# A change to a kernel

A Trainium2 kernel in raw Bass. Each change is traced through the code before it is run; then its result is given, and at the end why.

## The inputs

From the reference program:

~~~python
D_MODEL = 1024
BATCH = 1
SEQ = 256
DEPTH = 1
N_META = 16
CONV_WIDTH = 3
D_CONV = D_MODEL
CONV_GROUPS = 16
SB_HEAD_DIM = 64
SB_HEADS = 16
D_ATTN = SB_HEADS * SB_HEAD_DIM
N_BRANCH = 2
D_IN = 3 * D_CONV + 3 * D_ATTN + N_BRANCH * D_MODEL
D_FF = 2816
Q_BLOCK = 128
RMS_EPS = 1e-6
DEPTH_2 = 2
SSD_WIDTH = D_MODEL
SSD_HEAD_DIM = 64
SSD_HEADS = SSD_WIDTH // SSD_HEAD_DIM
SSD_GROUPS = 2
SSD_HEADS_PER_GROUP = SSD_HEADS // SSD_GROUPS
SSD_STATE = 64
SSD_CONV = 4
SSD_CHUNK = 128
SSD_CONV_DIM = SSD_WIDTH + 2 * SSD_GROUPS * SSD_STATE
GLA_HEADS = 8
GLA_VALUE_WIDTH = D_MODEL
GLA_KEY_WIDTH = D_MODEL // 2
GLA_HEAD_K = GLA_KEY_WIDTH // GLA_HEADS
GLA_HEAD_V = GLA_VALUE_WIDTH // GLA_HEADS
GLA_GATE_RANK = 16
GLA_GATE_NORMALIZER = 16.0
GLA_CHUNK = 64
EVEN_SPLITS = (SSD_WIDTH, SSD_CONV_DIM, SSD_HEADS, GLA_KEY_WIDTH, GLA_KEY_WIDTH, GLA_VALUE_WIDTH, GLA_GATE_RANK, GLA_VALUE_WIDTH)
EVEN_IN_WIDTH = sum(EVEN_SPLITS)
MOBA_HEADS = 16
MOBA_HEAD_DIM = 64
def setup_inputs(seed=0):
    out = dict(first_inputs(seed))
    for name, value in second_inputs(seed + 1).items():
        if name != "x":
            out[name + "_2"] = value
    return out
def setup_inputs(seed=0):
    import zlib
    import numpy as np
    out = dict(_drawn_inputs(seed))
    spreads = {}
    factors = {'b_gate': 7.532,
     'even_norm_2': 3.858,
     'even_conv_b_2': 6.131,
     'even_ssd_norm_2': 7.505,
     'even_gate_b_2': 5.795,
     'even_gla_norm_2': 8.0,
     'odd_norm_2': 8.0,
     'final_norm_2': 20.306,
     'even_d_skip_2': 22.345}
    for name, (base, spread) in spreads.items():
        noise = np.random.default_rng([zlib.crc32(name.encode()), seed]).standard_normal(out[name].shape)
        drawn = base * np.exp(spread * noise) if base else spread * noise
        out[name] = jnp.asarray(drawn.astype(out[name].dtype))
    for name, factor in factors.items():
        out[name] = (out[name] * factor).astype(out[name].dtype)
    return out
~~~

## The kernel

This version passes the check below. Parts that the changes do not touch are left out, as marked.

~~~python
from contextlib import ExitStack
import numpy as np
import concourse.bass as bass
from concourse import mybir
F32 = mybir.dt.float32
F32R = mybir.dt.float32r
I32 = mybir.dt.int32
ALU = mybir.AluOpType
ACT = mybir.ActivationFunctionType
AX_X = mybir.AxisListType.X
P = 128
D = 1024
KT = D // P
META = 16
L = 256
T = META + L
TA = META - 2
TC = TA - 2
NA = T - TA
# ... lines 20 to 23 left out
E_Z, E_XS, E_B, E_C, E_DT, E_Q, E_K, E_V, E_LR, E_G = 0, 1024, 2048, 2176, 2304, 2320, 2832, 3344, 4368, 4384
# ... lines 25 to 29 left out
def tiles_of_stream():
    out = []
    def w(stage, i, name, col, k=KT, k0=0):
        out.append((stage, i, [(name, kt, col) for kt in range(k0, k0 + k)], 1))
# ... lines 34 to 40 left out
        w("q", i, "w_in", 3072 + i * P)
        w("c", i, "w_in", 1024 + i * P)
        w("h", i, "w_in", 2048 + i * P)
        w("b", i, "w_in", i * P)
    for i in range(0, KT, 2):
        for j in (i, i + 1):
            w("gc", j, "w_in", 6144 + j * P)
            w("ga", j, "w_in", 7168 + j * P)
            w("pc", j, "w_proj_conv", j * P)
        for j in (i, i + 1):
            w("pa", j, "w_proj_attn", j * P)
    for i in range(KT):
        w("wo", i, "w_out", i * P)
    for i in range(FT):
        w("fu", i, "w_up_gate", i * P)
        w("fg", i, "w_up_gate", FF + i * P)
    for i in range(KT):
        w("fd", i, "w_down", i * P, FT)
# ... lines 59 to 73 stand in the diff
        w("eo1", i, "even_w_out_2", i * P)
    for i in range(KT):
        w("eo2", i, "even_w_out_2", i * P, k0=KT)
    for i in range(KT):
        w("mk", i, "odd_w_in_2", 1024 + i * P)
    for i in range(2):
        x("mv", i, "odd_w_in_2", 2048 + i * 512, 2, 4)
    for i in range(KT + MZ_LAG):
        if i < KT:
            w("mq", i, "odd_w_in_2", i * P)
        if i >= MZ_LAG:
            w("mz", i - MZ_LAG, "odd_w_in_2", 3072 + (i - MZ_LAG) * P)
    for i in range(KT):
        w("mo", i, "odd_w_out_2", i * P)
    return out
BPC = 8
CW = BPC * P
STREAM = tiles_of_stream()
FIRST_BLOCK, FIRST_OUT = {}, {}
_b = _o = 0
for _s, _i, _blocks, _n in STREAM:
    FIRST_BLOCK[_s, _i], FIRST_OUT[_s, _i] = _b, _o
    _b += len(_blocks)
    _o += _n
NBLOCKS, NOUTS = _b, _o
NCHUNKS = NBLOCKS // BPC
assert NCHUNKS * BPC == NBLOCKS
BLOCKS_OF = {(s, i): len(b) for s, i, b, n in STREAM}
OUTS_OF = {(s, i): n for s, i, b, n in STREAM}
PARAMS = {}
NPARAM = 0
for _name, _n in (("g_pre_mix", 8), ("g_post_mix", 8), ("g_pre_ffn", 8), ("g_post_ffn", 8), ("even_norm", 8),
                  ("ssd_norm", 8), ("odd_norm", 8), ("final_norm", 8), ("conv_mix", 24), ("b_gate", 16),
                  ("conv_ffn", 3 * FT), ("even_conv", 40), ("even_conv_b", 10), ("d_skip", 8), ("gate_b", 4),
                  ("gla_norm", 1), ("dt_bias", 1), ("a_log", 1)):
    PARAMS[_name] = NPARAM
# ... lines 110 to 116 stand in the diff
        _at = len(BANK_OF)
        _b = OTHER_BANKS[_s, _i][_o] if (_s, _i) in OTHER_BANKS else _at % 4
        EARLIER.append(max((m for m in range(_at) if BANK_OF[m] == _b), default=None))
        BANK_OF.append(_b)
def build(nc, xT, params, weights, masks, gate_w2, out, scratch):
    with ExitStack() as ctx:
        def sb(name, cols, dt=F32):
            return ctx.enter_context(nc.sbuf_tensor(name, [P, cols], dt))
        sems = {}
        def S(name):
            if name not in sems:
                sems[name] = ctx.enter_context(nc.semaphore(name))
            return sems[name]
        raw = sb("raw_weights", RAW * CW)
        whi = sb("weights_hi", RING * CW, F32R)
        wlo = sb("weights_lo", RING * CW, F32R)
        xhi_t = sb("x_hi", KT * T, F32R)
        xlo_t = sb("x_lo", KT * T, F32R)
# ... lines 135 to 144 left out
        arena = sb("arena", ARENA)
# ... lines 146 to 150 left out
        xhi, xlo, H = v3(xhi_t[:], KT), v3(xlo_t[:], KT), v3(h_t[:], KT)
# ... lines 152 to 194 left out
        fu = A4(2, NA)
# ... lines 196 to 207 left out
        zs = A5(2, L)
        gs = A5(4, L)
# ... lines 210 to 228 left out
        eg = A10(2, L)
# ... lines 230 to 257 left out
            def sig(self, ins, name, k=1):
                ins.then_inc(S(name), k)
                self.n[name] = self.n.get(name, 0) + k
                self.last = (name, self.n[name])
                return ins
            def step(self, ins):
                return self.sig(ins, self.own)
            def settle(self):
                if self.last:
                    self.eng.wait_ge(S(self.last[0]), self.last[1])
# ... lines 268 to 272 left out
        for s_, i_, b_, n_ in STREAM:
            f = FIRST_BLOCK[s_, i_]
            for j in range(len(b_)):
                if (f + j) % BPC == BPC - 1:
                    if j == len(b_) - 1:
                        freed[(f + j) // BPC] = ("out_ready", FIRST_OUT[s_, i_] + n_)
                    elif n_ > 1:
                        parts += 1
                        freed[(f + j) // BPC] = ("chunk_read", parts)
                    else:
                        parts += 1
                        freed[(f + j) // BPC] = ("chunk_read", parts)
        def chunk_of(tile):
            f = FIRST_BLOCK[tile]
            return [c for c in range(f // BPC, (f + BLOCKS_OF[tile]) // BPC + 1)
                    if f <= c * BPC + BPC - 1 < f + BLOCKS_OF[tile]]
        taken = {}
        cnt = {}
        for s_, i_, b_, n_ in STREAM:
            name = {"gc": "gate_raw", "ga": "gate_raw", "pc": "conv_merged", "pa": "att_merged", "wo": "mout_ready",
                    "fd": "mout_ready", "fu": "u_ready", "fg": "ffn_y", "es": "small_ready", "ez": "z_half",
                    "eg": "z_half", "ev": "v_taken", "eb": "conv_in",
                    "ec": "conv_in", "ex": "conv_in", "eo1": "eo1_taken", "eo2": "h_ready", "mo": "h_ready", "mz": "mz_half"}.get(s_, "out_taken")
            for o in range(n_):
                if name == "h_ready" and s_ == "eo2" and i_ == 0:
# ... lines 298 to 304 stand in the diff
        @block.sync
        def _(sp_):
            half = CW // 2
            cuts = (0, 2 * T, 4 * T, KT * T)
            def load_x(n):
                sp_.dma_start(h_t[:, cuts[n]:cuts[n + 1]], xT[:, cuts[n]:cuts[n + 1]]).then_inc(S(f"load_x{n}"), 16)
            load_x(0)
            sp_.dma_start(raw[:, 0:half], weights[0, :, 0:half]).then_inc(S("load_half"), 16)
            load_x(1)
            sp_.dma_start(raw[:, half:CW], weights[0, :, half:CW]).then_inc(S("raw0"), 16)
            load_x(2)
            for c in range(1, NCHUNKS):
                if c == RAW:
                    sp_.dma_start(msk[:], masks).then_inc(S("load_masks"), 16)
                if c >= RAW:
                    sp_.wait_ge(S("lo_ready"), c - RAW + 1)
                s = c % RAW
                sp_.dma_start(raw[:, s * CW:(s + 1) * CW], weights[c]).then_inc(S(f"raw{s}"), 16)
# ... lines 323 to 327 left out
        def _(pool):
# ... lines 329 to 371 left out
            def gla_products(p):
# ... lines 373 to 380 left out
                for e in range(2):
                    rows = slice(64 * e, 64 * e + 64)
                    g.settle()
                    g.step(nc.gpsimd.tensor_tensor(qg[rows, k, e, :], eg[rows, k, :], e_q[rows, k, :], ALU.mult))
# ... lines 385 to 415 left out
        def _(act):
# ... lines 417 to 434 left out
            def feed(tile):
                for _ in chunk_of(tile):
                    split_hi()
# ... lines 438 to 444 left out
            def inverse_rms(dst, width, total, nth, src=None, cols=None):
                act.wait_ge(S("sums_ready"), nth)
                src = bank(SSB)[:, 0:width] if src is None else src
                a.step(A(dst, src, ACT.Ln, scale=1.0 / total, bias=epsb))
                a.settle()
                a.sig(A(dst, dst, ACT.Exp, scale=-0.5), "rms_ready")
# ... lines 451 to 513 left out
            for i in range(0, KT, 2):
                for j in (i, i + 1):
                    for k, s_ in enumerate(("gc", "ga")):
                        if (s_, j) != ("gc", 0):
                            feed((s_, j))
# ... lines 519 to 543 left out
            feed(("fu", 0))
            feed(("fg", 0))
            inverse_rms(rinv[:, TA:T], NA, D, 3)
            for i in range(FT):
                if i > 1:
                    feed(("fu", i))
                act.wait_ge(S("u_ready"), i + 1)
                a.sig(A(fcv[:, i % 2, :], fu[:, i % 2, 0:L], ACT.Copy, scale=pcol("conv_ffn", i)), "tap_ready")
                if i == 0:
                    feed(("fu", 1))
                elif i > 1:
                    feed(("fg", i))
# ... lines 556 to 558 left out
                if i == 0:
                    feed(("fg", 1))
# ... lines 561 to 568 left out
            feed(("eb", 0))
            inverse_rms(rinv[:, META:T], L, D, 5)
            def tap(tile, ct, dst):
                n = CONVS.index(tile)
                act.wait_ge(S("conv_in"), n + 1)
                a.sig(A(dst, scr2[:, n % 2, 0:L], ACT.Identity, scale=pcol("even_conv", ct),
                        bias=pcol("even_conv_b", ct)), "conv_tap")
            def gate_logs(n):
# ... lines 577 to 579 left out
                for k in range(2):
                    b_ = bank(4)[:, L * k:L * k + L]
                    a.step(A(gtmp[:, k, :], b_, ACT.Abs, bias=pcol("gate_b", 2 * n + k), scale=-1.0))
                for k in range(2):
                    b_ = bank(4)[:, L * k:L * k + L]
                    a.step(A(grel[:, k, :], b_, ACT.Relu, bias=pcol("gate_b", 2 * n + k), scale=-1.0))
# ... lines 586 to 589 left out
            def half_tanh(tile, src):
                if tile in CONVS:
                    act.wait_ge(S("xconv"), CONVS.index(tile) + 1)
                else:
                    act.wait_ge(S("z_half"), taken[FIRST_OUT[tile]][1])
                a.sig(A(th[:, HALF[tile] % 2, :], src, ACT.Tanh), "z_tanh")
            def spread(u):
                act.dma_start(bc, scratch[2 * u:2 * u + 2, :].rearrange("(o h) t -> o h t", o=1)
                              .partition_broadcast(P)).then_inc(S("spread"), 16)
            act.wait_ge(S("small_ready"), 1)
            a.step(A(small1[0:16, :], sm[0:16, :], ACT.Abs, bias=pcol("dt_bias")[0:16]))
            a.step(A(small2[0:16, :], sm[0:16, :], ACT.Relu, bias=pcol("dt_bias")[0:16]))
            a.step(A(acol[0:16, 0:1], pcol("a_log")[0:16], ACT.Exp))
            act.wait_ge(S("act_step"), a.n["act_step"] - 2)
            a.step(A(small1[0:16, :], small1[0:16, :], ACT.Exp, scale=-1.0))
            a.settle()
            a.sig(A(small1[0:16, :], small1[0:16, :], ACT.Ln, bias=one[0:16]), "dt_ln")
            feed(("ec", 0))
            tap(("eb", 0), 8, bT)
            gate_logs(0)
            act.wait_ge(S("acs_ready"), 1)
            act.dma_start(scratch, acs[0:16, :]).then_inc(S("bc_out"), 16)
# ... lines 612 to 631 stand in the diff
                need(act, "y_ready", u - 1)
                for h in (2 * u, 2 * u + 1):
                    for t in range(2):
                        w_ = slice(0, L) if t == 0 else slice(L, CC)
                        a.step(A(dec[:, h % 4, w_], bc[:, h % 2, P * t:L], ACT.Relu,
                                 bias=tkc[:, t, LR_ROW + h:LR_ROW + h + 1], scale=-1.0))
                done = a.n["act_step"]
                for n, h in enumerate((2 * u, 2 * u + 1)):
                    act.wait_ge(S("act_step"), done - 2 + 2 * n)
                    a.sig(A(dec[:, h % 4, :], dec[:, h % 4, :], ACT.Exp, scale=-1.0), "decay_exp")
                if u + 1 < KT:
                    spread(u + 1)
            def take_values(p):
                need(act, "gla_o", p - 1)
                for o in range(2):
                    n = FIRST_OUT["ev", p] + o
                    act.wait_ge(S("out_ready"), n + 1)
                    a.sig(A(vb[:, p % 2, o, :], bank(BANK_OF[n])[:, 0:L], ACT.Copy, scale=rcol[:, o:o + 1]), "v_taken")
# ... lines 650 to 658 left out
            def gla_exps(p):
# ... lines 660 to 667 left out
                a.sig(A(eg[:, k, :], gcs[:, p, :], ACT.Exp, scale=-1.0 / 16), "gla_exp")
# ... lines 669 to 676 left out
                a.step(A(orv, bank(4), ACT.Ln, scale=1.0 / P, bias=epsb))
                a.settle()
                a.sig(A(orv, orv, ACT.Exp, scale=-0.5), "gla_rms")
            def gla_high(p):
                for h in (2 * p, 2 * p + 1):
                    act.wait_ge(S("gla_og"), h + 1)
                    a.sig(A(ehi[:, KT + h, :], gs[:, h % 4, :], ACT.Copy), "go_hi")
            feed(("ev", 0))
            decays(0)
            for p in range(4):
                u = 2 * p
                if p:
                    feed(("eq", p))
                    feed(("ek", p))
                    gla_squares(p - 1)
                gla_exps(p)
                if p:
                    feed(("ev", p))
# ... lines 695 to 705 stand in the diff
                ssd_high(u)
                if p < 3:
                    feed(("ex", u + 2))
                    tap(("ex", u + 2), u + 2, xs[:, u + 2, :])
                    half_tanh(("ex", u + 2), xs[:, u + 2, :])
                if p == 0:
                    gate_logs(1)
                feed(("ez", u + 1))
                half_tanh(("ez", u + 1), zs[:, 1, :])
                if p < 3:
                    decays(u + 2)
                feed(("eg", u + 1))
                half_tanh(("eg", u + 1), gs[:, (u + 1) % 4, :])
                ssd_high(u + 1)
                if p < 3:
                    feed(("ex", u + 3))
                    tap(("ex", u + 3), u + 3, xs[:, u + 3, :])
                    half_tanh(("ex", u + 3), xs[:, u + 3, :])
# ... lines 724 to 741 left out
            def soft_exp(j):
                for h in (2 * j, 2 * j + 1):
                    act.wait_ge(S("m_max"), h + 1)
                    q, s_ = h % 4, mst[:, h % 4, :]
                    a.step(A(pr[:, q, 0:P], pr[:, q, 0:P], ACT.Exp, scale=-1.0, bias=s_[:, 0:1],
                             accum_out=s_[:, 2:3]))
                    a.sig(A(pr[:, q, P:CC], pr[:, q, P:CC], ACT.Exp, scale=-1.0, bias=s_[:, 1:2],
                            accum_out=s_[:, 3:4]), "m_exp")
# ... lines 750 to 786 left out
        def _(dve):
            d = Steps(dve, "dve_step")
            V = nc.vector
            nxt = [0]
            TT, STT, TS = V.tensor_tensor, V.scalar_tensor_tensor, V.tensor_scalar
# ... lines 792 to 800 left out
            def feed(tile):
                for _ in chunk_of(tile):
                    split_lo()
            def result(tile, o=0, width=NA):
                n = FIRST_OUT[tile] + o
                dve.wait_ge(S("out_ready"), n + 1)
                return bank(BANK_OF[n])[:, 0:width]
            def x_low_of(kt, gain, t0, base):
                dve.wait_ge(S("x_hi"), base + kt + 1)
                d.sig(STT(out=xlo[:, kt, t0:T], in0=H[:, kt, t0:T], scalar=pcol(gain, kt),
# ... lines 811 to 838 left out
            for i in range(KT):
                r = result(("k", i), 0, T)
# ... lines 841 to 849 left out
            for i in range(2):
# ... lines 851 to 853 left out
                for o in range(3):
                    n = P if o < 2 else T - L
                    r = result(("v", i), o, 512)
# ... lines 857 to 859 left out
            def fail(h):
# ... lines 861 to 863 left out
                d.step(STT(out=fz[:, h % 2, :], in0=bank(4 + h % 2)[:, 0:ZC], scalar=0.0, in1=sp[:, h % 2, :],
# ... lines 865 to 867 left out
            def log_weight(h):
                dve.wait_ge(S("loga_ready"), h + 1)
                d.settle()
                d.sig(STT(out=fz[:, h % 2, :], in0=bank(4 + h % 2)[:, 0:ZC], scalar=0.0, in1=mask("stick_neg"),
# ... lines 872 to 880 left out
            for p in range(KT):
                r = result(("q", p), 0, NA)
                need(dve, "z_ready", p - 1)
                d.sig(STT(out=qpair[:, p % 2, TA:T], in0=r, scalar=0.125, in1=rinv[:, TA:T],
# ... lines 885 to 890 left out
                r = result(("c", p), 0, T - TC)
# ... lines 892 to 894 left out
                r = result(("h", p), 0, T - TC)
# ... lines 896 to 906 left out
                for j in (1, 2):
                    d.settle()
                    d.step(STT(out=c_, in0=ch[:, TC + j:T - 2 + j], scalar=pcol("conv_mix", KT * j + p), in1=c_,
# ... lines 910 to 912 left out
                r = result(("b", p), 0, NA)
# ... lines 914 to 921 left out
            def gate_raw(s, i, j):
                r = result((s, i), 0, NA)
# ... lines 924 to 926 left out
            def conv_branch(i):
                r = result(("pc", i), 0, NA)
# ... lines 929 to 935 left out
            for i in range(0, KT, 2):
# ... lines 937 to 943 left out
                for j in (i, i + 1):
                    r = result(("pa", j), 0, NA)
# ... lines 946 to 956 left out
            def out_tiles(stage, t0, base):
                for i in range(KT):
                    for _ in chunk_of((stage, i))[:-1]:
                        split_lo()
                    r = result((stage, i), 0, T - t0)
# ... lines 962 to 966 left out
            def post_norm(nth, gain_post, gain_pre, base, t0):
                dve.wait_ge(S("rms_ready"), nth)
                d.settle()
                def low(kt):
                    dve.wait_ge(S("x_hi"), base + kt + 1)
                    d.sig(STT(out=xlo[:, kt, t0:T], in0=H[:, kt, t0:T], scalar=pcol(gain_pre, kt),
                              in1=xhi[:, kt, t0:T].bitcast(F32), op0=ALU.mult, op1=ALU.subtract), "x_split")
                for kt in range(KT):
                    m = mout[:, kt, t0:T]
                    d.sig(STT(out=m, in0=m, scalar=pcol(gain_post, kt), in1=rpost[:, t0:T], op0=ALU.mult, op1=ALU.mult),
# ... lines 977 to 988 left out
            feed(("fu", 0))
            feed(("fg", 0))
            dve.wait_ge(S("rms_ready"), 3)
            for i in range(FT):
                u, c_ = fu[:, i % 2, :], fcv[:, i % 2, :]
                r = result(("fu", i), 0, NA)
# ... lines 995 to 997 left out
                if i != 1:
                    feed(("fu", max(i, 1)))
                dve.wait_ge(S("tap_ready"), i + 1)
                for j in (1, 2):
                    d.settle()
                    ins = STT(out=c_, in0=u[:, j:L + j], scalar=pcol("conv_ffn", FT * j + i), in1=c_,
                              op0=ALU.mult, op1=ALU.add)
                    d.sig(ins, "u_conv") if j == 2 else d.step(ins)
                r = result(("fg", i), 0, L)
# ... lines 1007 to 1009 left out
                if i != 1:
                    feed(("fg", max(i, 1)))
# ... lines 1012 to 1019 left out
            feed(("eb", 0))
            dve.wait_ge(S("rms_ready"), 5)
            rL = rinv[:, META:T]
            r = result(("es", 0), 0, L)
            d.sig(TT(sm, r, rL, ALU.mult), "small_ready")
            def conv_in(tile):
                r = result(tile, 0, L)
                d.settle()
                d.sig(TT(scr2[:, CONVS.index(tile) % 2, 3:3 + L], r, rL, ALU.mult), "conv_in")
            def conv_rest(tile, ct, dst):
                n = CONVS.index(tile)
                dve.wait_ge(S("conv_tap"), n + 1)
                for j in (1, 2, 3):
                    d.settle()
                    ins = STT(out=dst, in0=scr2[:, n % 2, j:L + j], scalar=pcol("even_conv", 10 * j + ct), in1=dst,
                              op0=ALU.mult, op1=ALU.add)
                    d.sig(ins, "xconv") if j == 3 else d.step(ins)
            def convolve(tile, ct, dst):
                conv_in(tile)
                feed(tile)
                conv_rest(tile, ct, dst)
            def z_full(tile, dst, src=None, name="dve_step", rows=slice(0, P)):
                src = dst if src is None else src
# ... lines 1043 to 1048 stand in the diff
                    d.sig(V.tensor_tensor_scan(gcs[:, 2 * n + k, :], mask("restart"), gtmp[:, k, :], 0.0, ALU.mult,
                                               ALU.add), "decay_sum")
            conv_in(("eb", 0))
            conv_in(("ec", 0))
            dve.wait_ge(S("dt_ln"), 1)
            d.step(TT(scans[0:16, :], small2[0:16, :], small1[0:16, :], ALU.add))
            d.step(TS(acol[0:16, 1:2], acol[0:16, 0:1], -1.0, None, ALU.mult))
            d.settle()
            d.step(TS(small2[0:16, :], scans[0:16, :], acol[0:16, 1:2], None, ALU.mult))
            d.settle()
            d.sig(V.tensor_tensor_scan(acs[0:16, :], mask("ones")[0:16, 0:L], small2[0:16, :], 0.0, ALU.mult, ALU.add),
                  "acs_ready")
            d.settle()
            d.sig(V.tensor_copy(scans[LR_ROW:LR_ROW + 16, :], acs[0:16, :]), "scans_ready")
            feed(("ec", 0))
# ... lines 1064 to 1077 stand in the diff
                need(dve, "gla_qk", p - 1)
                d.sig(STT(out=e_q[:, p % 2, :], in0=r, scalar=0.125, in1=rL, op0=ALU.mult, op1=ALU.mult), "out_taken")
            def take_keys(p):
                r = result(("ek", p), 0, L)
                d.sig(TT(e_k[:, p % 2, :], r, rL, ALU.mult), "out_taken")
            take_queries(0)
# ... lines 1084 to 1099 stand in the diff
                dtv = tkc[:, :, 2 * u:2 * u + 2].unsqueeze(3).to_broadcast([P, 2, 2, 64])
                d.sig(TT(xd.rearrange("p t (h c) -> p t h c", c=64),
                         bank(5)[:, 0:L].rearrange("p (t h c) -> p t h c", t=2, c=64), dtv, ALU.mult), "xd_ready")
            def ssd_y(u):
                dve.wait_ge(S("y_ready"), u + 1)
                d.sig(STT(out=xs[:, u, :], in0=xs[:, u, :], scalar=pcol("d_skip", u), in1=bank(5)[:, 0:L],
                          op0=ALU.mult, op1=ALU.add), "ssd_y")
            def gate_y(u):
                d.settle()
                d.sig(TT(xs[:, u, :], xs[:, u, :], zs[:, u % 2, :], ALU.mult), "yz_ready")
            def ssd_low(u):
                dve.wait_ge(S("ye_hi"), u + 1)
                d.sig(STT(out=elo[:, u, :], in0=xs[:, u, :], scalar=pcol("ssd_norm", u),
                          in1=ehi[:, u, :].bitcast(F32), op0=ALU.mult, op1=ALU.subtract), "ye_split")
            def gla_scores(p):
                dve.wait_ge(S("sc_ready"), p + 1)
                for t in range(2):
                    ins = V.copy_predicated(sc[:, t, :], mask("chunk").bitcast(I32), bank(6)[:, L * t:L * t + L])
                    d.sig(ins, "sc_taken") if t else d.step(ins)
            def gla_states(p):
# ... lines 1120 to 1122 left out
                for n in (1, 2):
                    d.settle()
                    ins = STT(out=st[:, n, :], in0=st[:, n - 1, :], scalar=eg[:, p % 2, 64 * n + 63:64 * n + 64],
                              in1=kv[n], op0=ALU.mult, op1=ALU.add)
                    d.sig(ins, "st_ready") if n == 2 else d.step(ins)
            def gla_norm(p):
                dve.wait_ge(S("gla_rms"), p + 1)
                for hh in range(2):
                    w_ = slice(L * hh, L * hh + L)
                    ins = STT(out=orv[:, w_], in0=bank(6)[:, w_], scalar=pcol("gla_norm"), in1=orv[:, w_],
# ... lines 1133 to 1135 left out
                for hh in range(2):
                    g_ = gs[:, (2 * p + hh) % 4, :]
                    d.sig(TT(g_, g_, orv[:, L * hh:L * hh + L], ALU.mult), "gla_og")
            def gla_low(p):
                for h in (2 * p, 2 * p + 1):
                    dve.wait_ge(S("go_hi"), h + 1)
                    d.sig(TT(elo[:, KT + h, :], gs[:, h % 4, :], ehi[:, KT + h, :].bitcast(F32), ALU.subtract),
                          "go_split")
            dve.wait_ge(S("tkc_ready"), 1)
            for p in range(4):
                u = 2 * p
                if p:
                    take_queries(p)
                    gla_states(p - 1)
                    feed(("eq", p))
                    z_full(("ex", u + 1), xs[:, u + 1, :], name="xsilu")
                    ssd_args(u)
                    take_keys(p)
                    feed(("ek", p))
                else:
                    ssd_args(0)
# ... lines 1157 to 1180 stand in the diff
                    conv_rest(("ex", u + 2), u + 2, xs[:, u + 2, :])
                z_half(("ez", u + 1), zs[:, 1, :])
                feed(("ez", u + 1))
                ssd_low(u)
                if p < 3:
                    z_full(("ex", u + 2), xs[:, u + 2, :], name="xsilu")
                z_half(("eg", u + 1), gs[:, (u + 1) % 4, :])
                ssd_y(u + 1)
                if p:
                    gla_scores(p)
                feed(("eg", u + 1))
                z_full(("ez", u + 1), zs[:, 1, :])
                gate_y(u + 1)
                z_full(("eg", u + 1), gs[:, (u + 1) % 4, :])
                ssd_low(u + 1)
                if p == 0:
                    decay_sums(1)
                    gla_scores(0)
                if p < 3:
                    convolve(("ex", u + 3), u + 3, xs[:, u + 3, :])
            gla_states(3)
            def residual(stage, then):
                for i in range(KT):
                    r = result((stage, i), 0, L)
# ... lines 1205 to 1212 left out
            for i in range(KT):
                r = result(("eo1", i), 0, L)
                t_ = zs[:, i % 2, :]
# ... lines 1216 to 1227 left out
            for i in range(KT):
                r = result(("mk", i), 0, L)
                d.sig(TT(mkT[:, i, :], r, rL, ALU.mult), "out_taken")
# ... lines 1231 to 1235 left out
            for i in range(2):
# ... lines 1237 to 1239 left out
                for o in range(2):
                    r = result(("mv", i), o, 512)
                    d.sig(TS(mval[:, o, 512 * i:512 * i + 512], r, rcol[:, o:o + 1], None, ALU.mult), "out_taken")
                split_lo()
            def scores_max(j):
                dve.wait_ge(S("s_ready"), j + 1)
                for h in (2 * j, 2 * j + 1):
                    s_, t_ = pr[:, h % 4, :], mst[:, h % 4, :]
                    b_ = bank(4 + 2 * (j % 2) + h % 2)
                    for t in range(2):
                        w_ = slice(0, P) if t == 0 else slice(P, CC)
                        ins = V.tensor_tensor_reduce(out=s_[:, w_], in0=b_[:, w_], in1=mask("causal_neg")[:, w_],
# ... lines 1252 to 1254 left out
            def normalise(j):
# ... lines 1256 to 1260 left out
                for h in (2 * j, 2 * j + 1):
                    s_, t_ = pr[:, h % 4, :], mst[:, h % 4, :]
                    for t in range(2):
                        w_ = slice(0, P) if t == 0 else slice(P, CC)
                        ins = TS(s_[:, w_], s_[:, w_], t_[:, 6 + t:7 + t], None, ALU.mult)
# ... lines 1266 to 1273 left out
            for i in range(KT + 1):
                if i >= 1:
                    scores_max(i - 1)
                if i < KT:
                    r = result(("mq", i), 0, L)
                    need(dve, "s_ready", i - 1)
                    d.sig(STT(out=mqp[:, i % 2, :], in0=r, scalar=0.125, in1=rL, op0=ALU.mult, op1=ALU.mult),
# ... lines 1281 to 1286 left out
                if i >= MZ_LAG:
                    j = i - MZ_LAG
                    r = result(("mz", j), 0, L)
                    d.settle()
                    d.sig(STT(out=mz[:, j % 2, :], in0=r, scalar=0.5, in1=rL, op0=ALU.mult, op1=ALU.mult), "mz_half")
# ... lines 1292 to 1294 left out
                if i >= MZ_LAG:
                    dve.wait_ge(S("mz_tanh"), j + 1)
                    d.step(STT(out=mzs[:, j % 4, :], in0=mzs[:, j % 4, :], scalar=1.0, in1=mz[:, j % 2, :],
# ... lines 1298 to 1304 left out
            d.sig(STT(out=mout[:, KT - 1, 0:L], in0=H[:, KT - 1, META:T], scalar=pcol("final_norm", KT - 1), in1=rL,
                      op0=ALU.mult, op1=ALU.mult), "final")
            for i in range(KT - 1):
                d.sig(TT(mout[:, i, 0:L], mout[:, i, 0:L], rL, ALU.mult), "final")
        @block.tensor
        def _(pe):
# ... lines 1311 to 1317 left out
            def project(tile, hi, lo, a, b, ready=None, toks=None):
                f, nb, no = FIRST_BLOCK[tile], BLOCKS_OF[tile], FIRST_OUT[tile]
                for o in range(OUTS_OF[tile]):
                    bank_free(no + o)
                step = 1 if toks is None else nb // KT
                for j in range(0, nb, step):
                    c, kt = (f + j) // BPC, j // step
                    at = (c % RING) * CW + ((f + j) % BPC) * P
                    if c == 0 and j == 0:
                        pe.wait_ge(S("lo_half"), 1)
                    elif c == 0 and j == BPC // 2:
                        pe.wait_ge(S("lo_ready"), 1)
                    elif (f + j) % BPC == 0 or j == 0:
                        pe.wait_ge(S("lo_ready"), c + 1)
                    if ready is not None:
                        ready(kt)
                    first, last = j == 0, j + step >= nb
                    outs = [None] if toks is None else toks
                    for o, tok in enumerate(outs):
                        for n, (w_, x_) in enumerate(((whi, hi), (whi, lo), (wlo, hi))):
                            wt = w_[:, at:at + step * P]
                            s0, s1 = first and n == 0, last and n == 2
                            if tok is None:
                                ins = mm(bank(BANK_OF[no])[:, 0:b - a], wt, x_[:, kt, a:b], start=s0, stop=s1)
                            else:
                                t0, t1 = tok
                                ins = mm(bank(BANK_OF[no + o])[0:t1 - t0, 0:step * P], x_[:, kt, t0:t1], wt,
                                         start=s0, stop=s1)
                        if last:
                            ins.then_inc(S("out_ready"), 1)
                    if (f + j + step) % BPC == 0 and not last:
                        ins.then_inc(S("chunk_read"), 1)
            def project_together(tiles, hi, lo, spans, ready, after=None):
                for tile in tiles:
                    bank_free(FIRST_OUT[tile])
                for kt in range(KT):
                    ready(kt)
                    for tile, (a, b) in zip(tiles, spans):
# ... lines 1356 to 1361 left out
                        for n, (w_, x_) in enumerate(((whi, hi), (whi, lo), (wlo, hi))):
# ... lines 1363 to 1380 left out
            def rinv_by_token(starts, nth):
                pe.wait_ge(S("rms_ready"), nth)
                for n, (t0, t1) in enumerate(starts):
# ... lines 1384 to 1386 left out
            toksL = [(META, META + P), (META + P, T)]
# ... lines 1388 to 1398 left out
            for i in range(2):
                project(("v", i), xhi, xlo, 0, T, toks=toks3)
            def scores(p):
                pe.wait_ge(S("out_taken"), Q_TAKEN[p])
                need(pe, "loga_taken", 2 * p)
                for n, (c0, k0, t0) in enumerate(SEG):
# ... lines 1405 to 1421 left out
            def attend(p):
                pe.wait_ge(S("a_ready"), 2 * p + 2)
                need(pe, "att_split", p - 1)
                for n, (c0, k0, t0) in enumerate(SEG):
# ... lines 1426 to 1473 left out
            rest_of_sum(KT, TA)
            stay_busy(9)
            project_together([("fu", 0), ("fg", 0), ("fu", 1)], xhi, xlo, [(TA, T), (META, T), (TA, T)], x_ready(KT))
            project(("fg", 1), xhi, xlo, META, T, lambda kt: total(2, TA) if kt == 3 else None)
            for i in range(2, FT):
                project(("fu", i), xhi, xlo, TA, T)
                project(("fg", i), xhi, xlo, META, T)
            for i in range(KT):
                project(("fd", i), fhi, flo, 0, L,
                        (lambda kt: pe.wait_ge(S("ffn_split"), kt + 1)) if i == 0 else
                        (lambda kt: most_of_sum(2, META) if kt == FT - 2 else None) if i == KT - 1 else None)
            rest_of_sum(3 * KT, META)
            stay_busy(9)
            project_together([("es", 0), ("eb", 0), ("ec", 0)], xhi, xlo, [(META, T)] * 3, x_ready(2 * KT))
            def low_ranks(n):
                for k in range(2):
                    i = 2 * n + k
# ... lines 1491 to 1500 stand in the diff
            for t in range(2):
# ... lines 1502 to 1508 stand in the diff
                for t in range(2):
# ... lines 1510 to 1515 stand in the diff
                for t in range(2):
                    ins = tr(bank(5)[:, P * t:P * t + P], xs[:, u, P * t:P * t + P], ident)
                ins.then_inc(S("xT_ready"), 1)
            def ssd_heads(u):
                pe.wait_ge(S("xd_ready"), u + 1)
                for h in (2 * u, 2 * u + 1):
                    pe.wait_ge(S("m_ready"), h + 1)
                    rows = slice(64 * (h % 2), 64 * (h % 2) + 64)
                    for t in range(2):
                        ins = mm(bank(5)[rows, P * t:L], xd[:, t, rows], dec[:, h % 4, (0, L)[t]:(L, CC)[t]],
                                 start=t == 0, stop=t == 1, skip_group_check=True)
                ins.then_inc(S("y_ready"), 1)
            def ssd_sums():
                pe.wait_ge(S("sum_part"), KT - 1)
                mm(bank(SSB)[:, 0:L], ones, sqacc, start=True, stop=True).then_inc(S("sums_ready"), 1)
            def turn_keys(p):
                pe.wait_ge(S("gla_kl"), p + 1)
# ... lines 1533 to 1561 left out
                        mm(ob[:, e, P * t:P * t + P], vb[:, p % 2, t, P * e:P * e + P], sc[:, t, P * e:P * e + P],
                           start=t == 0 and e == 0, stop=False, skip_group_check=True)
                for n in (1, 2, 3):
                    ins = mm(ob[:, :, 64 * n:64 * n + 64], st[:, n - 1, :], qg[:, p % 2, :, 64 * n:64 * n + 64],
                             start=False, stop=n == 3, skip_group_check=True)
                ins.then_inc(S("gla_o"), 1)
            def gla_sums(p):
                pe.wait_ge(S("gla_sq"), p + 1)
                mm(bank(4), ones, osq, start=True, stop=True).then_inc(S("gla_sums"), 1)
            pe.wait_ge(S("tkc_ready"), 1)
            for p in range(4):
                u = 2 * p
                if p:
                    project(("eq", p), xhi, xlo, META, T)
                    turn_x(u)
                    gla_kv(p - 1)
                    project(("ek", p), xhi, xlo, META, T)
                    gla_out(p - 1)
# ... lines 1580 to 1600 stand in the diff
                gla_scores(p)
                if p < 3:
                    project(("ex", u + 3), xhi, xlo, META, T)
            def last_scan(kt):
                if kt == 2:
                    gla_kv(3)
                if kt == 5:
                    gla_out(3)
            project_together([("eo1", i) for i in range(3)], ehi, elo, [(0, L)] * 3,
                             lambda kt: pe.wait_ge(S("ye_split"), kt + 1), last_scan)
            gla_sums(3)
            project(("eo1", 3), ehi, elo, 0, L)
            ssd_sums()
            for i in range(4, KT):
                project(("eo1", i), ehi, elo, 0, L)
            for i in range(KT):
                project(("eo2", i), ehi[:, KT:], elo[:, KT:], 0, L,
                        (lambda kt: pe.wait_ge(S("go_split"), kt + 1)) if i == 0 else None)
# ... lines 1619 to 1623 left out
            rinv_by_token(toksL, 7).then_inc(S("rinv_T"), 1)
            for i in range(2):
                project(("mv", i), xhi, xlo, META, T, toks=toksL)
# ... lines 1627 to 1644 left out
            def m_attend(j):
                pe.wait_ge(S("p_taken"), 2 * j + 2)
                b_ = bank(4 + 2 * (j % 2))
                for t, (c0, c1) in enumerate(((0, L), (L, CC))):
                    for e in range(2):
                        h, rows = 2 * j + e, slice(64 * e, 64 * e + 64)
                        ins = mm(b_[rows, P * t:L], mval[:, t, 64 * h:64 * h + 64], prT[:, e, c0:c1],
# ... lines 1652 to 1707 left out
def kernel(**inputs):
# ... lines 1709 to 1711 left out
    mats = {k: f[k][0] for k in ("w_in", "w_proj_conv", "w_proj_attn", "w_out", "w_up_gate", "w_down", "even_w_in_2",
                                 "even_w_out_2", "odd_w_in_2", "odd_w_out_2")}
    small = np.zeros((D, P), np.float32)
    small[:, 0:16] = mats["even_w_in_2"][:, E_DT:E_DT + 16]
    small[:, LR_ROW:LR_ROW + 16] = mats["even_w_in_2"][:, E_LR:E_LR + 16]
# ... lines 1717 to 1719 left out
    for _, _, blocks, _ in STREAM:
# ... lines 1721 to 1750 left out
~~~

## The check

Each version is built for the chip and then run in the instruction-level simulator with its race detector on. The run must end, and the outputs must be finite and agree with the reference within bounds. A version can fail by a data race, a semaphore race, a deadlock, NaN or inf, wrong values, a read of memory that it has not written, or a refusal by the build. The simulator fills memory that was never written with NaN and refuses most reads of bytes that still belong to an earlier tile.

## Change 1, to the kernel above

~~~diff
--- before.py
+++ after.py
@@ -59,15 +59,18 @@
     w("es", 0, "small", 0)
     w("eb", 0, "even_w_in_2", E_B)
     w("ec", 0, "even_w_in_2", E_C)
-    for i in (0, 1):
-        w("ex", i, "even_w_in_2", E_XS + i * P)
+    w("ex", 0, "even_w_in_2", E_XS)
+    w("ez", 0, "even_w_in_2", E_Z)
+    w("eg", 0, "even_w_in_2", E_G)
+    w("ex", 1, "even_w_in_2", E_XS + P)
     for p in range(4):
         w("eq", p, "even_w_in_2", E_Q + p * P)
         w("ek", p, "even_w_in_2", E_K + p * P)
         x("ev", p, "even_w_in_2", E_V + p * 256, 2, 2)
         for u in (2 * p, 2 * p + 1):
-            w("ez", u, "even_w_in_2", E_Z + u * P)
-            w("eg", u, "even_w_in_2", E_G + u * P)
+            if u:
+                w("ez", u, "even_w_in_2", E_Z + u * P)
+                w("eg", u, "even_w_in_2", E_G + u * P)
             if u + 2 < KT:
                 w("ex", u + 2, "even_w_in_2", E_XS + (u + 2) * P)
     for i in range(KT):
@@ -110,7 +113,7 @@
     NPARAM += _n
 RAW = 4
 RING = 4
-OTHER_BANKS = {("v", 0): (0, 1, 2), ("v", 1): (3, 4, 5), ("fu", 2): (4,), ("fg", 2): (5,), ("ex", 1): (5,)}
+OTHER_BANKS = {("v", 0): (0, 1, 2), ("v", 1): (3, 4, 5), ("fu", 2): (4,), ("fg", 2): (5,), ("ez", 0): (5,)}
 BANK_OF, EARLIER = [], []
 for _s, _i, _blocks, _n in STREAM:
     for _o in range(_n):
@@ -298,7 +301,9 @@
                     cnt[name] = 2 * KT
                 cnt[name] = cnt.get(name, 0) + 1
                 taken[FIRST_OUT[s_, i_] + o] = (name, cnt[name])
-        HALF = {t: n for n, t in enumerate((s_, i_) for s_, i_, b_, n_ in STREAM if s_ in ("eb", "ec", "ex", "ez", "eg"))}
+        FIRST_HALVES = [("eb", 0), ("ec", 0), ("ez", 0), ("ex", 0), ("eg", 0), ("ex", 1)]
+        HALVES = [(s_, i_) for s_, i_, b_, n_ in STREAM if s_ in ("eb", "ec", "ex", "ez", "eg")]
+        HALF = {t: n for n, t in enumerate(FIRST_HALVES + [t for t in HALVES if t not in FIRST_HALVES])}
         CONVS = [t for t in HALF if t[0] in ("eb", "ec", "ex")]
         K_TAKEN = [taken[FIRST_OUT["ek", p]][1] for p in range(4)]
         OUT_ORDER = [KT - 1] + list(range(KT - 1))
@@ -612,20 +617,26 @@
             feed(("ex", 0))
             tap(("ec", 0), 9, cvo)
             half_tanh(("eb", 0), bT)
-            feed(("ex", 1))
+            feed(("ez", 0))
             tap(("ex", 0), 0, xs[:, 0, :])
             half_tanh(("ec", 0), cvo)
+            feed(("eg", 0))
             act.wait_ge(S("bc_out"), 16)
             spread(0)
-            feed(("eq", 0))
+            act.wait_ge(S("xsilu"), 1)
+            half_tanh(("ez", 0), zs[:, 0, :])
+            feed(("ex", 1))
             tap(("ex", 1), 1, xs[:, 1, :])
             half_tanh(("ex", 0), xs[:, 0, :])
+            feed(("eq", 0))
+            half_tanh(("eg", 0), gs[:, 0, :])
             feed(("ek", 0))
             act.wait_ge(S("rinv_T"), 2)
             a.step(A(rcol[:, 0:1], bank(6)[:, 0:1], ACT.Copy))
             a.step(A(rcol[:, 1:2], bank(6)[:, P:P + 1], ACT.Copy))
             a.sig(A(tkc, bank(6)[:, 256:512].rearrange("p (a b) -> p a b", a=2), ACT.Copy), "tkc_ready")
             a.settle()
+            act.wait_ge(S("xsilu"), 3)
             half_tanh(("ex", 1), xs[:, 1, :])
             def decays(u):
                 act.wait_ge(S("spread"), 16 * (u + 1))
@@ -695,11 +706,13 @@
                 take_values(p)
                 if p:
                     gla_rms(p - 1)
-                feed(("ez", u))
-                half_tanh(("ez", u), zs[:, 0, :])
+                if p:
+                    feed(("ez", u))
+                    half_tanh(("ez", u), zs[:, 0, :])
                 decays(u + 1)
-                feed(("eg", u))
-                half_tanh(("eg", u), gs[:, u % 4, :])
+                if p:
+                    feed(("eg", u))
+                    half_tanh(("eg", u), gs[:, u % 4, :])
                 if p:
                     gla_high(p - 1)
                 take_keys(p)
@@ -1043,6 +1056,10 @@
                 n = HALF[tile]
                 dve.wait_ge(S("z_tanh"), n + 1)
                 d.sig(STT(out=dst, in0=th[rows, n % 2, :], scalar=1.0, in1=src, op0=ALU.add, op1=ALU.mult), name)
+            def z_half(tile, dst):
+                r = result(tile, 0, L)
+                d.settle()
+                d.sig(STT(out=dst, in0=r, scalar=0.5, in1=rL, op0=ALU.mult, op1=ALU.mult), "z_half")
             def decay_sums(n):
                 dve.wait_ge(S("gate_sp"), n + 1)
                 for k in range(2):
@@ -1064,14 +1081,19 @@
             conv_rest(("eb", 0), 8, bT)
             conv_in(("ex", 0))
             feed(("ex", 0))
+            z_half(("ez", 0), zs[:, 0, :])
+            feed(("ez", 0))
             conv_rest(("ec", 0), 9, cvo)
             z_full(("eb", 0), bT, name="xsilu")
+            z_half(("eg", 0), gs[:, 0, :])
+            feed(("eg", 0))
             conv_in(("ex", 1))
             feed(("ex", 1))
             decay_sums(0)
             for g_ in range(2):
                 r = slice(64 * g_, 64 * g_ + 64)
                 z_full(("ec", 0), cT[r, g_, :], cvo[r], "xsilu" if g_ else "dve_step", r)
+            z_full(("ez", 0), zs[:, 0, :])
             conv_rest(("ex", 0), 0, xs[:, 0, :])
             def take_queries(p):
                 r = result(("eq", p), 0, L)
@@ -1084,16 +1106,13 @@
             feed(("eq", 0))
             conv_rest(("ex", 1), 1, xs[:, 1, :])
             z_full(("ex", 0), xs[:, 0, :], name="xsilu")
+            z_full(("eg", 0), gs[:, 0, :])
             take_keys(0)
             feed(("ek", 0))
             z_full(("ex", 1), xs[:, 1, :], name="xsilu")
             for g_ in range(2):
                 dve.wait_ge(S("cb_ready"), g_ + 1)
                 d.sig(TT(cb[:, g_, :], bank(4 + g_)[:, 0:CC], mask("causal"), ALU.mult), "cb_taken")
-            def z_half(tile, dst):
-                r = result(tile, 0, L)
-                d.settle()
-                d.sig(STT(out=dst, in0=r, scalar=0.5, in1=rL, op0=ALU.mult, op1=ALU.mult), "z_half")
             def ssd_args(u):
                 dve.wait_ge(S("xT_ready"), u + 1)
                 d.settle()
@@ -1157,24 +1176,21 @@
                 feed(("ev", p))
                 if p:
                     ssd_y(u)
-                z_half(("ez", u), zs[:, 0, :])
-                if p:
+                    z_half(("ez", u), zs[:, 0, :])
                     gla_norm(p - 1)
-                feed(("ez", u))
-                if p:
+                    feed(("ez", u))
                     ssd_args(u + 1)
-                z_half(("eg", u), gs[:, u % 4, :])
-                feed(("eg", u))
-                if p == 0:
-                    ssd_y(0)
-                z_full(("ez", u), zs[:, 0, :])
-                gate_y(u)
-                z_full(("eg", u), gs[:, u % 4, :])
-                if p:
+                    z_half(("eg", u), gs[:, u % 4, :])
+                    feed(("eg", u))
+                    z_full(("ez", u), zs[:, 0, :])
+                    gate_y(u)
+                    z_full(("eg", u), gs[:, u % 4, :])
                     gla_low(p - 1)
                 if p < 3:
                     conv_in(("ex", u + 2))
                 if p == 0:
+                    ssd_y(0)
+                    gate_y(0)
                     ssd_args(1)
                 if p < 3:
                     feed(("ex", u + 2))
@@ -1491,10 +1507,12 @@
                     ins = mm(bank(4)[:, L * k:L * k + L], gw2[:, P * i:P * i + P], sm, start=True, stop=True)
                 ins.then_inc(S("lowrank"), 1)
             project(("ex", 0), xhi, xlo, META, T, lambda kt: total(3, META) if kt == 3 else None)
-            project(("ex", 1), xhi, xlo, META, T)
+            project(("ez", 0), xhi, xlo, META, T)
             pe.wait_ge(S("load_gate"), 16)
             pe.wait_ge(S("small_ready"), 1)
             low_ranks(0)
+            project(("eg", 0), xhi, xlo, META, T)
+            project(("ex", 1), xhi, xlo, META, T)
             project(("eq", 0), xhi, xlo, META, T)
             rinv_by_token(toksL, 5)
             pe.wait_ge(S("scans_ready"), 1)
@@ -1502,7 +1520,6 @@
                 ins = tr(bank(6)[:, 256 + P * t:256 + P * t + P], scans[:, P * t:P * t + P], ident)
             ins.then_inc(S("rinv_T"), 1)
             project(("ek", 0), xhi, xlo, META, T)
-            project(("ev", 0), xhi, xlo, META, T, toks=toksL)
             pe.wait_ge(S("xsilu"), 2)
             pe.wait_ge(S("gate_ln"), 1)
             for g_ in range(2):
@@ -1510,6 +1527,7 @@
                     ins = mm(bank(4 + g_)[:, (0, L)[t]:(L, CC)[t]], bT[:, P * t:P * t + P], cT[:, g_, P * t:L],
                              start=t == 0, stop=t == 1, skip_group_check=True)
                 ins.then_inc(S("cb_ready"), 1)
+            project(("ev", 0), xhi, xlo, META, T, toks=toksL)
             def turn_x(u):
                 pe.wait_ge(S("xsilu"), 2 + u + 1)
                 need(pe, "ssd_y", u)
@@ -1580,21 +1598,19 @@
                     project(("ev", p), xhi, xlo, META, T, toks=toksL)
                     ssd_heads(u)
                     gla_sums(p - 1)
-                project(("ez", u), xhi, xlo, META, T)
-                if p:
+                    project(("ez", u), xhi, xlo, META, T)
                     turn_x(u + 1)
+                    project(("eg", u), xhi, xlo, META, T)
                 else:
                     pe.wait_ge(S("cb_taken"), 2)
                     turn_x(0)
-                project(("eg", u), xhi, xlo, META, T)
-                if p == 0:
+                    project(("ex", 2), xhi, xlo, META, T)
                     ssd_heads(0)
                     low_ranks(1)
+                    turn_x(1)
                 turn_keys(p)
-                if p < 3:
+                if 0 < p < 3:
                     project(("ex", u + 2), xhi, xlo, META, T)
-                if p == 0:
-                    turn_x(1)
                 project(("ez", u + 1), xhi, xlo, META, T)
                 ssd_heads(u + 1)
                 project(("eg", u + 1), xhi, xlo, META, T)
~~~

### Trace

1. The hunks, in order.
 - Stream: the order becomes es, eb, ec, ex0, ez0, eg0, ex1, eq0, ek0, ev0, ex2, ez1, eg1, ex3.
 - `OTHER_BANKS`: bank 5 passes from ex1 to ez0.
 - `HALF`: an explicit prefix, which sets the `th` slots, the `z_tanh` counts and `CONVS`.
 - ACT prologue: feeds of ez0 and eg0, their tanhs, and waits `xsilu >= 1` and `>= 3`.
 - ACT loop: the `("ez", u)` and `("eg", u)` work runs only for p > 0.
 - DVE: `z_half` is defined earlier. `zs[:,0]` and `gs[:,0]` are filled in the prologue. The p = 0 body becomes conv_in ex2, ssd_y(0), gate_y(0), ssd_args(1).
 - PE: ez0 and eg0 move forward, ev0 moves behind the cb products, and in p = 0 ex2 follows turn_x(0) and turn_x(1) precedes turn_keys(0).

2. Does PE project in stream order? `out_ready` is compared with `n + 1`. PE issues es/eb/ec together, then ex0, ez0, eg0, ex1, eq0, ek0, ev0. In p = 0 it issues ex2, ez1, eg1, ex3. For p = 1 it issues eq1, ek1, ev1, ez2, eg2, ex4, ez3, eg3, ex5. For p = 3 no ex remains. Every entry matches the stream, so the counts line up.

3. Are the banks freed? Let es have output index a. Then eb is a+1, ec a+2, ex0 a+3, ez0 a+4 (bank 5), eg0 a+5, ex1 a+6, eq0 a+7, ek0 a+8, ev0 a+9 and a+10, ex2 a+11. Modulo 4, eg0 takes eb's bank (`conv_in` 1) and ex1 takes ec's (`conv_in` 2). eq0 takes ex0's (`conv_in` 3) and ek0 takes es's (`small_ready`). ev0 takes the banks of eg0 (`z_half` 2) and ex1 (`conv_in` 4). `EARLIER` and `taken` are computed from the new stream. DVE drains in the same per-name order: conv_in eb, ec, ex0, ex1, ex2; z_half ez0, eg0, ez1, eg1. These close.

4. Bank 5 is also written by hand-placed matmuls. Can the second cb product (`bank(4 + g_)` with g_ = 1) overwrite ez0 before its read? PE first does `pe.wait_ge(S("xsilu"), 2)`. The second xsilu is DVE's z_full(ec) with g_ = 1, which follows z_half(ez0), the reader, in the DVE queue. conv_rest(ec), between them, settles on a later DVE step. VectorE is a strict FIFO engine by the Trainium skill's queue text. turn_x(0) waits `cb_taken` 2, and turn_x(1) has `need(pe, "ssd_y", u)`, so bank 5 is read by ssd_y(0) before it is rewritten. low_ranks(1) in bank 4 also stands after the `cb_taken` wait. This closes.

5. Does the ACT tanh order equal `HALF`? HALF: eb 0, ec 1, ez0 2, ex0 3, eg0 4, ex1 5, then ex2 6, ez1 7, eg1 8, ex3 9, ez2 10, eg2 11. ACT calls half_tanh in exactly that order, in the prologue and in the loop. `CONVS` is eb, ec, ex0, ex1, ex2, the order of conv_in, tap and conv_rest. Thus `z_tanh` n+1 means the right tile.

6. Can ACT overwrite a `th` slot that DVE still has to read?
 - ez0, slot 0 over eb: `act.wait_ge(S("xsilu"), 1)` is z_full(eb).
 - ex0, slot 1 over ec: half_tanh waits `xconv` 3; conv_rest(ex0) follows z_full(ec) and z_full(ez0), and its settle covers them.
 - eg0, slot 0 over ez0: the same `xconv` 3 has already been passed.
 - ex1, slot 1 over ex0: `xsilu` 3 is z_full(ex0).
 - ex2, slot 0 over eg0: `xconv` 5, after z_full(eg0).
 - ez1, slot 1 over ex1: z_half(ez1), `z_half` 3, follows z_full(ex1).
 - eg1 over ex2: z_half(eg1) follows z_full(ex2). ex3 over ez1: conv_rest(ex3) follows z_full(ez1).
 - In the middle, ez2 over eg1 and eg2 over ex3: their z_half calls come after the z_full calls concerned.
 All close by a named wait.

7. `scr2` slots: conv_in(ex1) has n = 3, slot 1, last used by ec. conv_rest(ec) stands before it on DVE and waits for ACT's tap through `conv_tap` 2. conv_in(ex2) reuses slot 0 after conv_rest(ex0). This closes.

8. Do the weight feeds keep pace? The split counters advance by chunk, so calls must follow the stream. ACT: ex0, ez0, eg0, ex1, eq0, ek0, ev0, ex2, ez1, eg1, ex3. DVE has the same sequence. The split bodies are left out; each of these DVE feeds but ev0's comes after that tile's result, so splits must run ahead by up to four slots. PE's ex2 through eg1 therefore depend on feeds no later than ex2's, and DVE's feed(ex2) comes after ex2, ssd_heads(0) and turn_x(1).

9. Is there a cycle in the prologue? ACT gate_logs(0) needs low_ranks(0), which sits after the fifth projection as before. DVE feed(ez0) needs ACT feed(ez0), after half_tanh(eb) on `xconv` 1; DVE has already done conv_rest(eb). DVE conv_rest(ec) needs tap(ec), earlier on ACT. DVE feed(eg0) needs ACT past half_tanh(ec) on `xconv` 2, already given. DVE feed(ex1) needs ACT past `xsilu` 1 and `z_half` 1, both given. z_full(ez0) needs `z_tanh` 3, before ACT's feed(ex1). DVE feed(eq0) needs half_tanh(ex0) on `xconv` 3, given just before take_queries(0). z_full(eg0) needs `z_tanh` 5, which ACT gives after feed(eq0). z_full(ex1) needs `rinv_T` 2 and `xsilu` 3; PE gives the former before ek0. No cycle.

10. Is there a cycle in p = 0? PE: cb, ev0, turn_x(0) on `xsilu` 3 and `cb_taken` 2, ex2, ssd_heads(0), low_ranks(1), turn_x(1), turn_keys(0). DVE: ssd_args(0) on `xT_ready` 1, feed(ev0), conv_in(ex2), ssd_y(0) on `y_ready` 1, gate_y(0), ssd_args(1) on `xT_ready` 2. turn_x(1) wants `xsilu` 4 and ssd_y(0), both before DVE's ssd_args(1). ACT reaches decays(1) without needing turn_keys. ssd_high(0) then wants gate_y(0), already issued. ssd_args(1) overwrites `xd` only after ssd_y(0) has seen `y_ready` 1. Pool's loop is left out and unchanged; turn_x(1) needs nothing new from it beyond the first two `m_ready`. No cycle is visible.

11. Are the early writes of `zs[:,0]` and `gs[:,0]` safe? Both come from the `A5` view of the arena, and the offsets are left out. PE has finished the FFN down projection before ez0's output exists. Whether a prologue temporary shares those bytes cannot be read off the printed lines. The in-place z_full follows ACT's tanh read by `z_tanh`, gate_y(0) settles, and gla_norm(0), the first user of `gs[:,0]`, runs in p = 1.

12. Are the operands legal? z_half reads one PSUM tensor and `rL` from SBUF, as existing STT calls do. `rL` is set after `rms_ready` 5, before the first call. No new buffer is allocated.

13. Weighing: no fault is established. The riskiest access is the reuse of `th` by the earlier tanhs; `act.wait_ge(S("xsilu"), 1)`, `act.wait_ge(S("xsilu"), 3)` and the `xconv` 3 wait close it. The remaining doubt is the unseen arena layout. The forecast is a pass.

Verdict before the run: it passes the check (chance of passing: 82 in 100).

### Result

The version passed the check.

## Why change 1 passed

A near version failed with a data race:

~~~text
RaceCondition: Single-core race (core 0)
WRITE(arena) without proper synchronization with prior op READ(arena) which is DVE instruction #557, but this WRITE is only synchronized with DVE instructions through #556.
Prior Instruction I-4312 : DVE TensorScalarPtr wait:S[z_tanh]>=4 out=[dt.float32@arena_set:[[17600, 128], [1, 256]]] in=[dt.float32@arena_set+6144:[[17600, 128], [1, 256]], 1, dt.float32@arena_set:[[17600, 128], [1, 256]]] op0=AluOpType.add reverse0=False op1=AluOpType.mult reverse1=False apply_transpose=False is_tensor_scalar_addr=False is_scalar_tensor_tensor=True is_tensor_tensor_scan=False negate_second_output=False  update:S[xsilu]++1
[cut]
~~~

From that version to this one:

~~~diff
--- before.py
+++ after.py
@@ -637,4 +637,5 @@
             a.sig(A(tkc, bank(6)[:, 256:512].rearrange("p (a b) -> p a b", a=2), ACT.Copy), "tkc_ready")
             a.settle()
+            act.wait_ge(S("xsilu"), 3)
             half_tanh(("ex", 1), xs[:, 1, :])
             def decays(u):
~~~

The easiest place to break is the two-slot `th` buffer. `FIRST_HALVES` makes ex0 number 3 and ex1 number 5, so both use slot 1. `half_tanh(("ex", 1), xs[:, 1, :])` waits for `xconv` 4, the last step of `conv_rest(("ex", 1), 1, xs[:, 1, :])`. DVE issues `z_full(("ex", 0), xs[:, 0, :], name="xsilu")`, the reader of that slot, only after that step. `xsilu` counts eb 1, ec 2, ex0 3, so `act.wait_ge(S("xsilu"), 3)` makes ACT's overwrite wait for the read.

The near version lacks only that line. Its message names DVE #557, waiting `S[z_tanh]>=4` (number 3, ex0) and updating `S[xsilu]++1`: `z_full` of ex0. The write was ordered only through #556, likely the last ex1 convolution step. The writing instruction is not printed; likely it is ex1's tanh into slot 1.

Before the change ex0 was number 2 and ex1 number 3. Slot 1 then last held ec, whose `z_full` preceded `conv_rest(("ex", 1), ...)`, so `xconv` 4 covered it. The rule, from the message and the code: a wait on a DVE step orders nothing that DVE issues after it.

On a chip. No chip run of this version is shown, and a pass in the simulator leaves that open.

The trace in hindsight. The forecast was right. Step 6 decided it: "ex1, slot 1 over ex0: `xsilu` 3 is z_full(ex0)" is the reuse that the near version left open, and step 13 names that wait as one of those closing the riskiest access. Step 8 rested on the left-out split bodies, step 10 on Pool's left-out loop, step 11 on the left-out arena offsets. The simulator pass settles those doubts for the simulator: no race, deadlock or overlap was reported there.

To carry over. When tiles are renumbered in a two-slot buffer, find each slot's new previous reader, and check that the writer's wait counts, directly or through another engine's wait, that reader itself or a compute step or drain issued after it on the same queue, and not only a step issued before it.
